# A change to a kernel

A Trainium2 kernel in raw Bass. Each change is traced through the code before it is run; then its result is given, and at the end why.

## The inputs

From the reference program:

~~~python
D_MODEL = 2048
BATCH = 1
SEQ = 512
DEPTH = 1
DEC_BATCH = 1
DEC_SEQ = 64
PAST_LEN = 512
CHUNK = 64
HEAD_DIM = 64
N_HEADS_A = D_MODEL // (2 * HEAD_DIM)
N_KV_A = max(1, N_HEADS_A // 8)
Q_PER_KV = N_HEADS_A // N_KV_A
N_HEADS_B = D_MODEL // (2 * HEAD_DIM)
WINDOW = 128
WIN_CHUNKS = WINDOW // CHUNK
ROPE_THETA = 10000.0
D_FF = 4 * D_MODEL
D_PLE = 256
Q_BLOCK = 128
LN_EPS = 1e-5
ATTN_SCALE = HEAD_DIM ** -0.5
D_A = N_HEADS_A * HEAD_DIM
D_KV_A = N_KV_A * HEAD_DIM
D_B = N_HEADS_B * HEAD_DIM
D_MIX = D_A + D_B
D_IN = D_A + 2 * D_KV_A + 3 * D_B + N_HEADS_B
SPLITS = (D_A, D_A + D_KV_A, D_A + 2 * D_KV_A, D_A + 2 * D_KV_A + D_B,
          D_A + 2 * D_KV_A + 2 * D_B, D_A + 2 * D_KV_A + 3 * D_B)
DEEPNORM_ALPHA = (2.0 * DEPTH) ** 0.25
DEEPNORM_BETA = (8.0 * DEPTH) ** -0.25
kernel_name = "hybrid_swa_sink_fox_stream_step"
_drawn_inputs = setup_inputs
def setup_inputs(seed: int = 0) -> dict:
    key = jax.random.key(seed)
    ks = jax.random.split(key, 24)
    n = jax.random.normal
    f32 = jnp.float32
    swa_len = min(WINDOW, PAST_LEN)
    return {
        "x_prompt": n(ks[0], (BATCH, SEQ, D_MODEL), f32),
        "x_sample": n(ks[1], (DEC_BATCH, DEC_SEQ, D_MODEL), f32),
        "p_prompt": n(ks[2], (DEPTH, BATCH, SEQ, D_PLE), f32),
        "p_sample": n(ks[3], (DEPTH, DEC_BATCH, DEC_SEQ, D_PLE), f32),
        "cache_swa_k": n(ks[4], (DEPTH, DEC_BATCH, swa_len, N_KV_A, HEAD_DIM), f32),
        "cache_swa_v": n(ks[5], (DEPTH, DEC_BATCH, swa_len, N_KV_A, HEAD_DIM), f32),
        "cache_fox_k": n(ks[6], (DEPTH, DEC_BATCH, PAST_LEN, N_HEADS_B, HEAD_DIM), f32),
        "cache_fox_v": n(ks[7], (DEPTH, DEC_BATCH, PAST_LEN, N_HEADS_B, HEAD_DIM), f32),
        "cache_fox_logf": jax.nn.log_sigmoid(3.0 + n(ks[8], (DEPTH, DEC_BATCH, PAST_LEN, N_HEADS_B), f32)),
        "ln0_g": 1.0 + 0.02 * n(ks[9], (D_MODEL,), f32),
        "ln0_b": 0.02 * n(ks[10], (D_MODEL,), f32),
        "w_in": n(ks[11], (DEPTH, D_MODEL, D_IN), f32) * D_MODEL ** -0.5,
        "b_f": 3.0 + 0.5 * n(ks[12], (DEPTH, N_HEADS_B), f32),
        "sinks": n(ks[13], (DEPTH, N_HEADS_A), f32),
        "w_o": n(ks[14], (DEPTH, D_MIX, D_MODEL), f32) * (D_MIX ** -0.5 * DEEPNORM_BETA),
        "ln1_g": 1.0 + 0.02 * n(ks[15], (DEPTH, D_MODEL), f32),
        "ln1_b": 0.02 * n(ks[16], (DEPTH, D_MODEL), f32),
        "w_up": n(ks[17], (DEPTH, D_MODEL, D_FF), f32) * D_MODEL ** -0.5,
        "w_down": n(ks[18], (DEPTH, D_FF, D_MODEL), f32) * (D_FF ** -0.5 * DEEPNORM_BETA),
        "ln2_g": 1.0 + 0.02 * n(ks[19], (DEPTH, D_MODEL), f32),
        "ln2_b": 0.02 * n(ks[20], (DEPTH, D_MODEL), f32),
        "w_pg": n(ks[21], (DEPTH, D_MODEL, D_MODEL), f32) * D_MODEL ** -0.5,
        "b_pg": 0.02 * n(ks[22], (DEPTH, D_MODEL), f32),
        "w_pe": n(ks[23], (DEPTH, D_PLE, D_MODEL), f32) * D_PLE ** -0.5,
    }
def setup_inputs(seed=0):
    import zlib
    import numpy as np
    out = dict(_drawn_inputs(seed))
    spreads = {}
    factors = {'cache_fox_logf': 64.0,
     'ln0_g': 2.766,
     'sinks': 44.536,
     'ln1_g': 2.931,
     'ln1_b': 3.098,
     'ln2_g': 9.548,
     'ln2_b': 9.408,
     'b_pg': 64.0,
     'cache_fox_k': 3.13,
     'cache_fox_v': 4.035,
     'ln0_b': 4.527}
    for name, (base, spread) in spreads.items():
        noise = np.random.default_rng([zlib.crc32(name.encode()), seed]).standard_normal(out[name].shape)
        drawn = base * np.exp(spread * noise) if base else spread * noise
        out[name] = __import__('jax').numpy.asarray(drawn.astype(out[name].dtype))
    for name, factor in factors.items():
        out[name] = (out[name] * factor).astype(out[name].dtype)
    return out
~~~

## The kernel

This version passes the check below. Parts that the changes do not touch are left out, as marked.

~~~python
import concourse.bass as bass
from concourse import mybir
from contextlib import ExitStack
D = 2048
PROMPT, SAMPLE = 512, 64
TOK = PROMPT + SAMPLE
HALF = TOK // 2
KT = D // 128
PAST = 512
WIN = 128
PAD = 16
PAIRS = 8
FF_BLOCKS = 16
EPS = 1e-5
ALPHA = 2.0 ** 0.25
SCALE = 0.125
NEG = -(2.0 ** 100)
RING = 4
U_KV = 0
U_QA = U_KV + 6
U_FOX = U_QA + 2 * PAIRS
U_O = U_FOX + 6 * PAIRS
U_MLP = U_O + 2 * KT
U_PE = U_MLP + 12
U_PG = U_PE + 4
UNITS = U_PG + 2 * KT
STREAMED = 16 * FF_BLOCKS - 12
T_KV = 0
T_QA = T_KV + 3
T_FOX = T_QA + PAIRS
T_O = T_FOX + 3 * PAIRS
T_MLP = T_O + KT
T_PE = T_MLP + 6
T_PG = T_PE + KT
IN_MISC = {T_KV: 1024, T_KV + 1: 0, T_MLP + 2: 0, T_MLP + 3: 1024, T_PG + 2: 0, T_PG + 3: 1024}
FF_PAIRS = 2 * FF_BLOCKS
FIRST_PAIR = 3
UPS = FF_PAIRS - FIRST_PAIR
CHUNKS = 8
DOWNS = 4 * CHUNKS
BATCHES = UPS + DOWNS
P1, P2, P6, P5, P7, P3, P4 = range(7)
ORDER = (P1, P2, P6, P5, P7, P3, P4)
EDGE_UP = (P1, P2, P3, P6, P5, P7, P4)
FIRST_DOWN = (P1, P2, P3, P4, P6, P5, P7)
PRODUCTS = 7 * BATCHES
SOURCE = {P1: 0, P2: 1, P6: 0, P5: 2, P7: 2, P3: 1, P4: 3}
SAVED = {P1: 0, P2: 1, P3: 2, P6: 3, P5: 4, P7: 5, P4: 6}
REGION = {P1: 1, P2: 3, P3: 0, P4: 2, P6: 4, P5: 5, P7: 6}
LATE = FF_PAIRS - 2
TEMP = {P6: 0, P5: 1, P7: 2, P4: 3}
LAST_UP = 7 * UPS
def ring_slot(u):
    return u % RING if u < U_PE else (u + 3) % RING
def ring_turn(u):
    return u // RING + 1 if u < U_PE else (U_PE - ring_slot(u) + RING - 1) // RING + (u - U_PE) // RING + 1
def edge(n):
    return n == UPS - 1
def order(n):
    return EDGE_UP if edge(n) else FIRST_DOWN if n == UPS else ORDER
def batch_of(g):
    return g // 7, order(g // 7)[g % 7]
def place(n, s):
    return 7 * n + order(n).index(s)
def sums_needed(n, s):
    if edge(n) or n == UPS:
        return {P5: 1, P6: 2, P3: 3, P7: 4}.get(s, 0)
    return {P5: 1, P6: 2, P7: 3, P3: 4}.get(s, 0)
STEPS = 10
SLOTS = STEPS + 4
SWA_FIRST = 15
SWA_SLOTS = {c: c - SWA_FIRST for c in range(SWA_FIRST, SWA_FIRST + SLOTS + 1)}
SPLIT_AT = (11, 13)
# ... lines 74 to 79 stand in the diff
F_SUM = F_G + TOK
F_ALL = TOK + PAST
F_HI = F_X
F_LO = F_HI + F_ALL
F_NHI = F_LO + F_ALL
F_NLO = F_SUM + F_ALL
F_C = F_NLO + F_ALL
F_ONE = F_C + PAST
N_CONSTS = 9
CACHE_COL = TOK
P_COLS = PAST + SAMPLE
SINK_A, SINK_B = 1, 258
LAST_SLOTS = {4: [0], 5: [1, 2], **{c: [c - 3] for c in range(6, 13)}, 13: [10, 11], 14: [12, 13]}
LAST_READY = 10
def lin(const, i, step):
    return const if i is None else i * step + const
class Chain:
    def __init__(self, eng, sem):
        self.eng, self.sem, self.n, self.i, self.step, self.start = eng, sem, 0, None, 0, 0
    def add(self, ins):
        ins.then_inc(self.sem, 1)
        self.n += 1
        return ins
    def wait(self, back=0):
        self.eng.wait_ge(self.sem, lin(self.n - back, self.i, self.step))
    def enter(self, i, step):
        self.i, self.step, self.start = i, step, self.n
    def leave(self, count):
        assert self.n - self.start == self.step, (self.n - self.start, self.step)
        self.n, self.i = self.start + self.step * count, None
class Ahead:
    def __init__(self, split):
        self.split, self.next, self.limit = split, 0, U_PE
    def upto(self, u, i=None, du=0):
        while self.next <= min(u, self.limit - 1):
            self.split(self.next, i, du)
            self.next += 1
    def leave(self, count, du):
        self.next += du * (count - 1)
def feature_tile(tensor, kt):
    if isinstance(kt, int):
        return tensor[:, kt, :]
    return tensor[:, bass.ds(kt, 1), :].rearrange("p o t -> p (o t)")
def halves(ap):
    return ap.rearrange("p (a b) -> p a b", a=2)
def freed(n):
    return n % 2, n // 2 + 2
LEAD = 8
ROWS_0 = ((0, 128), (128, 128), (256, 128), (384, 128), (512, 64))
ROWS_1 = ((0, 128), (128, 128), (256, 32), (288, 128), (416, 128), (544, 32))
LN_PARTS = ((0, ROWS_0, 0, 3), (0, ROWS_0, 3, 5), (1, ROWS_1, 0, 3), (1, ROWS_1, 3, 6), (2, ROWS_0, 0, 5))
def ln_tokens(p):
    L, rows, a, b = LN_PARTS[p]
    return rows[a][0], rows[b - 1][0] + rows[b - 1][1]
def half_order():
    return [(c, 0) for c in range(LEAD)] + [(c, 1) for c in range(LEAD)] + [(c, None) for c in range(LEAD, KT)]
def half_unit(u, c, h):
    if h == 0:
        return u + min(1 + c // 2, 3)
    return u + 1 + c // 2 if h is None else u + 4 if c == LEAD - 2 else u
def tokens_of(h):
    return slice(0, TOK) if h is None else slice(HALF * h, HALF * h + HALF)
def step_of(s):
    return (s % 2, s // 2)
def span(kind, j):
    head, qt = step_of(j)
    if kind == "swa":
        keys = 128 if qt == 0 else 256 if qt < 4 else WIN + SAMPLE
        return 512 * (j % 2) + (SINK_A if head == 0 else SINK_B - keys), 1 + keys
    return (512 * (j % 2), 128 * (qt + 1)) if qt < 4 else (0, PAST + SAMPLE)
def turn_width(kind, qt):
    if kind == "swa":
        return 128 if qt == 0 else 256 if qt < 4 else 128
    return 128 * (qt + 1) if qt < 4 else 5 * SAMPLE
def build(nc, t):
    f32, f32r = mybir.dt.float32, mybir.dt.float32r
    ACT, ALU = mybir.ActivationFunctionType, mybir.AluOpType
    AX = mybir.AxisListType.X
    outer = ExitStack()
    with outer:
        def sb(name, shape, dt=f32, scope=outer):
            return scope.enter_context(nc.sbuf_tensor(name, shape, dt))
        def sem(name):
            return outer.enter_context(nc.semaphore(name))
        ident_r = sb("ident_r", [128, 128], f32r)
        ident = ident_r.bitcast(f32)
        mean_w = sb("mean_w", [128, 1])
        cols = sb("cols", [128, 7 * KT])
        stat = sb("stat", [128, 3, 3])
        mv = sb("mv", [128, 6, 2])
        lnv = sb("lnv", [128, 6, 6])
        sb("pad", [128, PAD])
        ring = ExitStack()
        w_raw = sb("w_raw", [128, RING, 1024], f32, ring)
        w_hi = sb("w_hi", [128, RING, 1024], f32r, ring)
# ... lines 175 to 184 stand in the diff
        stage_r = sb("stage_r", [128, 7, HALF], f32r, spare)
        spare.close()
        ring.close()
        raw = [[sb(f"raw0_{q}", [128, 1024]) for q in range(4)], [None] * 4]
        o_hi, o_lo = [None] * 3, [None] * 3
        for part, o in (("hi", o_hi), ("lo", o_lo)):
            o[2] = sb(f"o_{part}2", [128, 1024], f32r)
            raw[1][0 if part == "hi" else 1] = sb("raw1_0" if part == "hi" else "raw1_1", [128, 1024])
            o[0] = sb(f"o_{part}0", [128, 1024], f32r)
            o[1] = sb(f"o_{part}1", [128, 1024], f32r)
        for q in (2, 3):
            raw[1][q] = sb(f"raw1_{q}", [128, 1024])
        lower = ExitStack()
        dop = sb("dop", [128, 7, 2, 8, HALF], f32r, lower)
        acc = sb("acc", [128, KT, TOK], f32, lower)
        lower.close()
        x_hi = sb("x_hi", [128, KT, TOK], f32r, lower)
        x_lo = sb("x_lo", [128, KT, TOK], f32r, lower)
        early = ExitStack()
        st = sb("st", [128, 2, TOK], f32, early)
        SH, WK = st[:, 0, :], st[:, 1, :]
        tri_r = sb("tri_r", [128, 128], f32r, early)
        tri_f = sb("tri_f", [128, 128], f32, early)
        swa = ExitStack()
        sums = sb("sums", [128, 2, TOK], f32, swa)
        S1, S2 = sums[:, 0, :], sums[:, 1, :]
        swa.close()
        sq1 = sb("sq1", [128, 2, TOK], f32r, swa)
        win_r = sb("win_r", [128, 256], f32r, swa)
        sinks = sb("sinks", [128, 2 * PAIRS], f32, swa)
        sk1 = sb("sk1", [128, 2, TOK + WIN], f32r, swa)
        sk2 = sb("sk2", [128, 2, TOK + WIN], f32r, swa)
        sv = sb("sv", [128, 6, 128], f32, swa)
        cos_t = sb("cos_t", [128, TOK], f32, swa)
        sin_t = sb("sin_t", [128, TOK], f32, swa)
        win_f = sb("win_f", [128, 256], f32, swa)
        ident_f = sb("ident_f", [128, 128], f32, swa)
        bst0 = sb("bst0", [128, 5, 24], f32, swa)
        bf = sb("bf", [16, 1], f32, swa)
        z_t = sb("z_t", [128, TOK], f32, swa)
        rot = sb("rot", [128, TOK], f32, swa)
        rot2 = sb("rot2", [128, TOK], f32, swa)
        k_rot = sb("k_rot", [128, TOK], f32, swa)
# ... lines 228 to 233 stand in the diff
        fq2 = sb("fq2", [128, 2, TOK], f32r, fox)
        fv = sb("fv", [128, 5, 128], f32, fox)
        f_p = sb("f_p", [128, 4, P_COLS], f32, fox)
        v_t = sb("v_t", [128, TOK], f32, fox)
        k_t = sb("k_t", [128, TOK], f32, fox)
        c_t = sb("c_t", [128, PAST], f32, fox)
        fk1 = sb("fk1", [128, 2, TOK], f32r, fox)
# ... lines 241 to 246 stand in the diff
        t_f = sb("t_f", [128, 8, 4, 2, HALF], f32, mlp)
        mlp.close()
        t_r = sb("t_r", [128, 8, 4, 2, HALF], f32r, mlp)
        c_blk = sb("c_blk", [128, 4, HALF], f32, mlp)
        f_blk = sb("f_blk", [128, 8, HALF], f32, mlp)
        c_two = sb("c_two", [128, 4, HALF], f32, mlp)
        mlp.close()
        sb("t_below", [128, 8, 4, 2, HALF], f32, mlp)
        sb("c_below", [128, 4, HALF], f32, mlp)
        f_blk_r = sb("f_blk_r", [128, 8, HALF], f32r, mlp)
        mlp.close()
        late = ExitStack()
        early_p = ExitStack()
        p_hi = sb("p_hi", [128, 2, TOK], f32r, late)
        pe_a = sb("pe_a", [128, 2, TOK], f32, late)
        p_lo = sb("p_lo", [128, 2, TOK], f32r, late)
        pe_b = sb("pe_b", [128, 2, TOK], f32, late)
        p_raw = sb("p_raw", [128, 2, TOK], f32, early_p)
        early_p.close()
        ln2_rows = sb("ln2_rows", [128, 2, TOK], f32, late)
        pe_c = sb("pe_c", [128, KT - 4, TOK], f32, late)
        bst2 = sb("bst2", [128, 5, 24], f32, late)
        late.close()
        lower.close()
        MEANS = (S1, ln1_rows[:, 0, :], ln2_rows[:, 0, :])
        ROOTS = (SH, ln1_rows[:, 1, :], ln2_rows[:, 1, :])
        def pe_out(k):
            return pe_a[:, k, :] if k < 2 else pe_b[:, k - 2, :] if k < 4 else pe_c[:, k - 4, :]
        hid_saved_at = nc.dram_tensor("hid_operands", [7, 128, 2, FF_PAIRS, HALF], f32, kind="Internal").ap()
        h_at = nc.dram_tensor("h_rows", [128, KT, TOK], f32, kind="Internal").ap()
        tiles_ps = [outer.enter_context(nc.psum_tensor(f"tile{k}", [128, 2, 512], f32)) for k in range(2)]
        misc = outer.enter_context(nc.psum_tensor("misc", [128, 2048], f32))
        scores_ps, turn_ps, out_ps = misc[:, 0:1024], misc[:, 1024:1536], misc[:, 1536:2048]
        def misc_halves(first):
            return misc[:, first:first + 1024].rearrange("p (a b) -> p a b", a=2)[:, :, 0:HALF]
        def stat_bank(i):
            k = i % 8 if i < 12 else (5, 7, 1, 3)[i % 4]
            return tiles_ps[k // 2][:, k % 2, :] if k < 4 else misc[:, 512 * (k - 4):512 * (k - 4) + 512]
        def stat_group(i):
            return (i // 3, i % 3) if i < 12 else ((i - 12) // 2, 3 + i % 2)
        def stat_before(i):
            return i - 8 if i < 12 else (5, 7, 9, 11)[i - 12] if i < 16 else i - 4
        def ln_bank(p, what):
            if p == 4:
                return misc[:, 1024 * what:1024 * what + TOK]
            a, b = ln_tokens(p)
            first = (1024, 0)[what] + 512 * (p % 2)
            return misc[:, first:first + b - a]
        def tile_ps(n):
            return misc_halves(IN_MISC[n]) if n in IN_MISC else tiles_ps[n % 2][:, :, 0:HALF]
        x_landed = [[sem(f"x_landed{k}_{h}") for k in range(4)] for h in range(2)]
        consts, cols_landed = sem("consts"), sem("cols_landed")
        settled = sem("settled")
        w_landed = [sem(f"w_landed{k}") for k in range(RING)]
        w_hi_done = sem("w_hi_done")
        w_split = sem("w_split")
        units_begun = sem("units_begun")
        tile_done = sem("tile_done")
        tile_free = [sem(f"tile_free{k}") for k in range(2)]
        masks = sem("masks")
        zeroed_p, zeroed_v = sem("zeroed_p"), sem("zeroed_v")
# ... lines 308 to 329 left out
        turned = sem("turned")
        turn_out = sem("turn_out")
        weighed = sem("weighed")
# ... lines 333 to 363 left out
        def sink_col(pair, head, i, dp):
            if i is None:
                return sinks[:, 2 * pair + head:2 * pair + head + 1].to_broadcast([128, 2])
            return sinks[:, bass.ds(i * (2 * dp) + (2 * pair + head), 1)].to_broadcast([128, 2])
        def sink_places(head):
            at = (SINK_A, SINK_B)[head]
# ... lines 370 to 459 left out
        def _(pe):
# ... lines 461 to 494 left out
            def half_quad(n, u, L, x_gen, widths=(128,) * 4, between=None):
# ... lines 496 to 498 left out
                for c, h in half_order():
# ... lines 500 to 509 left out
                    for j, width in enumerate(widths):
                        at = 512 * (c % 2) + 128 * j
                        ins = products(tile_ps(n + j)[0:width], w_hi[:, slot, at:at + width], w_lo[:, slot, at:at + width],
# ... lines 513 to 516 left out
            def quad(n, u, x_gen, widths=(128,) * 4):
# ... lines 518 to 520 left out
                for c in range(KT):
# ... lines 522 to 525 left out
                    for j, width in enumerate(widths):
                        at = 512 * (c % 2) + 128 * j
                        ins = products(tile_ps(n + j)[0:width], w_hi[:, slot, at:at + width], w_lo[:, slot, at:at + width],
# ... lines 529 to 651 left out
                        ins = nc.tensor.matmul(ln_bank(p, what)[:, first:first + n], v.to_broadcast([n, 128]), eye[0:n, 0:n],
                                               start=True, stop=True)
                    ins.then_inc(ln_spread, 1)
            def attend(kind, j, pair, i=None, dp=0):
                g0, dg = STEPS * pair, STEPS * dp
                q1, k1, k2 = (sq1, sk1, sk2) if kind == "swa" else (fq1, fk1, fk2)
                p, pt = (s_p, s_pt) if kind == "swa" else (f_p, f_pt)
                if j < STEPS:
                    head, qt = step_of(j)
                    if j == 0:
                        pe.wait_ge(out_free, lin(2 * pair + 1, i, 2 * dp))
                        if kind == "swa":
                            pe.wait_ge(sinks_set, lin(pair + 1, i, dp))
                    both = kind == "fox" and qt == 4
                    pe.wait_ge(exp_done, lin(g0 + j + (2 if both else 1), i, dg))
                    lhs = slice(128 * qt, 128 * qt + 128) if qt < 4 else slice(TOK - 128, TOK)
                    ins = None
                    def score(at, width, ka, kb, key, mask=None):
                        dst = scores_ps[:, at:at + width]
                        qb = q1 if kind == "swa" else fq2
                        nc.tensor.matmul(dst, q1[:, head, lhs], ka[:, head, key:key + width], start=True, stop=False)
                        last = nc.tensor.matmul(dst, qb[:, head, lhs], kb[:, head, key:key + width], start=False,
                                                stop=mask is None)
                        if mask is not None:
                            m, mw = mask
                            last = nc.tensor.matmul(scores_ps[:, at + width - mw:at + width], ident_r[:, :], m,
                                                    start=False, stop=True)
                        return last
                    at = 512 * (j % 2)
                    if kind == "swa":
                        at = span(kind, j)[0] + (1 if head == 0 else 0)
                        if qt == 0:
                            ins = score(at, 128, k1, k2, 0, (win_r[:, 128:256], 128))
                        elif qt < 4:
                            ins = score(at, 256, k1, k2, 128 * (qt - 1), (win_r[:, :], 256))
                        else:
                            score(at, 128, k1, k2, CACHE_COL)
                            ins = score(at + WIN, SAMPLE, k1, k2, PROMPT)
                    else:
                        if qt < 4:
                            ins = score(at, 128 * (qt + 1), k1, k2, 0, (tri_r[:, :], 128))
                        else:
                            score(0, PAST, fc1, fc2, 0)
                            ins = score(512, SAMPLE, k1, k2, PROMPT, (tri_r[:, 64:128], SAMPLE))
                    ins.then_inc(scored, 1)
                if 3 <= j <= STEPS + 2:
                    s = j - 3
                    head, qt = step_of(s)
                    pe.wait_ge(normed, lin(g0 + s + 1, i, dg))
                    pe.wait_ge(turn_out, lin(g0 + s + 1, i, dg))
                    if qt == 4 and i is not None:
                        settle(pe)
                    cols_ = key_cols(kind, qt, head)
                    for k, col in enumerate(cols_):
                        if qt < 4:
                            ins = nc.tensor.transpose(turn_ps[:, 128 * k:128 * k + 128], p[:, s % 4, col:col + 128], ident[:, :])
                        else:
                            keys = SAMPLE if k == len(cols_) - 1 else 128
# ... lines 710 to 719 stand in the diff
                        pe.wait_ge(cv_landed, lin(16 * (pair - PAIRS) + 16, i, 16 * dp))
                    width = 128 if qt < 4 else SAMPLE
                    dst = out_ps[:, 128 * qt:128 * qt + 128] if qt < 4 else scores_ps[:, 512 - SAMPLE:512]
                    vals = value_tiles(kind, qt)
                    for k, (vt, at) in enumerate(vals):
                        keys = SAMPLE if qt == 4 and k == len(vals) - 1 else 128
# ... lines 726 to 732 stand in the diff
            def key_cols(kind, qt, head):
                if kind == "swa":
                    first = 1 - head
                    return [first] if qt == 0 else [first, first + 128]
                return [128 * k for k in range(qt + 1)]
            def value_tiles(kind, qt):
                if kind == "swa":
                    return [(sv, 0)] if qt == 0 else [(sv, qt - 1), (sv, qt)] if qt < 4 else [(sv, 5), (sv, 4)]
                return [(fv, k) for k in range(qt + 1)] if qt < 4 else [(c_v, k) for k in range(4)] + [(fv, 4)]
            def turn_values(src):
                for k in range(4):
                    nc.tensor.transpose(scores_ps[:, 128 * k:128 * k + 128], src[:, 128 * k:128 * k + 128], ident[:, :])
                return nc.tensor.transpose(scores_ps[0:64, 512:640], src[:, 512:576], ident[:, :])
            ln_turn(0, 16)
            pe.wait_ge(zeroed_v, 2)
            ln_broadcast(0, ident_f)
            def second_spread(c, h):
                if (c, h) == (2, 0):
                    ln_turn(16, 20)
                if (c, h) == (6, 0):
                    ln_broadcast(1, ident_f)
            half_quad(T_KV, U_KV, 0, 0, (128, 128, 16, 128), between=second_spread)
            def swa_between(c, pair, i=None, dp=0):
                if pair:
                    swa_rest(c, pair - 1, i, dp)
                if c == SWA_FIRST:
                    pe.wait_ge(op_dve, lin(OP_KV + 2 * pair + 2, i, 2 * dp))
                if c >= SWA_FIRST:
                    attend("swa", SWA_SLOTS[c], pair, i, dp)
            def swa_rest(c, pair, i=None, dp=0):
                if SWA_SLOTS.get(KT + c, SLOTS) < SLOTS:
                    attend("swa", SWA_SLOTS[KT + c], pair, i, dp)
            def swa_keys_ready():
                pe.wait_ge(op_dve, OP_KV)
                pe.wait_ge(op_pool, OP_KV)
                pe.wait_ge(zeroed_p, ZERO_SWA)
                pe.wait_ge(sv_ready, 2)
                pe.wait_ge(masks, 3)
                pe.wait_ge(consts, 16 * N_CONSTS)
            def first_between(c):
                if c == 2:
                    pe.wait_ge(va_out, 1)
                    turn_values(va_t).then_inc(va_turned, 1)
                if c == SWA_FIRST:
                    swa_keys_ready()
                if c >= SWA_FIRST:
                    swa_between(c, 0)
            tile(T_QA + 1, U_QA + 2, between=first_between)
            for q in range(2, 8):
                tile(T_QA + q, U_QA + 2 * q, between=lambda c, q=q: swa_between(c, q - 1))
            def fox_between(c, q, i=None, dp=0, slots=FOX_SLOTS):
                pair = PAIRS + q
                if c == 2:
                    wait_freed(pe, T_FOX + 3 * q, i, 3 * dp)
                    pe.wait_ge(exp_done, lin(STEPS * pair + 2, i, STEPS * dp))
                    pe.wait_ge(out_free, lin(2 * pair + 1, i, 2 * dp))
                    turn_values(v_t).then_inc(v_turned, 1)
                if c == min(slots):
# ... lines 791 to 795 left out
                for j in slots.get(c, ()):
                    attend("fox", j, pair, i, dp)
# ... lines 798 to 861 left out
                    if groups < 20:
                        if groups == 0:
                            pe.wait_ge(down_evac, 7 * DOWNS)
                        ln_group(groups)
                        ln_group(groups + 1)
                        groups += 2
                if u == 2:
                    ln_broadcast(4, ident)
            quad(T_PG, U_PG, 3)
            for k in range(4, KT):
                tile(T_PG + k, U_PG + 2 * k)
        @block.scalar
        def _(act):
            def copy(out, in_, scale=1.0, func=ACT.Copy):
                return nc.scalar.activation(out, in_, func, scale=scale)
            def split(u, i, du):
                act.wait_ge(w_landed[ring_slot(u)], lin(16 * ring_turn(u), i, 4 * du))
                act.wait_ge(units_begun, lin(u + 1, i, du))
                if u == U_PE + 1:
                    act.wait_ge(prod_done, PRODUCTS)
                copy(w_hi[:, ring_slot(u), :], w_raw[:, ring_slot(u), :]).then_inc(w_hi_done, 1)
            ahead = Ahead(split)
            def ln_square(L, c, src):
                act.wait_ge(ln_cent, c + KT * (L - 1) + 1)
                act.wait_ge(ln_s2, c + KT * (L - 1) + 1)
                nc.scalar.activation(WK, src, ACT.Square).then_inc(ln_sq, 1)
            def ln_root(p):
                L, rows, a, b = LN_PARTS[p]
                if a == 0:
                    nc.scalar.activation(lnv[:, 5, :], lnv[:, 4, :], ACT.Sqrt)
                act.wait_ge(ln_var, p + 1)
                nc.scalar.activation(lnv[:, 2, a:b], lnv[:, 1, a:b], ACT.Sqrt).then_inc(ln_sd, 1)
            def ln_mean(p):
                act.wait_ge(ln_spread, 2 * p + 1)
                a, b = ln_tokens(p)
                copy(MEANS[LN_PARTS[p][0]][:, a:b], ln_bank(p, 0)).then_inc(ln_mu, 1)
            def ln_apply_halves(L, u, between):
                for c, h in half_order():
                    between(c, h)
                    if c % 2 == 0:
                        ahead.upto(half_unit(u, c, h))
                    half, at = h == 0, tokens_of(h)
                    act.wait_ge(half_mul if half else ln_mul, (LEAD if half else KT) * L + c + 1)
                    g, b = 2 * L * KT + c, (2 * L + 1) * KT + c
                    nc.scalar.activation(acc[:, c, at], acc[:, c, at], ACT.Identity, bias=cols[:, b:b + 1],
                                         scale=cols[:, g:g + 1]).then_inc(half_h if half else ln_h, 1)
                    act.wait_ge(half_h if half else ln_h, (LEAD if half else KT) * L + c + 1)
                    copy(x_hi[:, c, at], acc[:, c, at]).then_inc(half_hi if half else x_hi_done, 1)
            def ln_apply(L, gen, u, first=0, last=KT):
                for c in range(first, last):
                    if c % 2 == 0:
                        ahead.upto(u + 1 + c // 2)
                    act.wait_ge(ln_mul, KT * L + c + 1)
                    g, b = 2 * L * KT + c, (2 * L + 1) * KT + c
                    nc.scalar.activation(acc[:, c, :], acc[:, c, :], ACT.Identity, bias=cols[:, b:b + 1],
                                         scale=cols[:, g:g + 1]).then_inc(ln_h, 1)
                    act.wait_ge(ln_h, KT * L + c + 1)
                    copy(x_hi[:, c, :], acc[:, c, :]).then_inc(x_hi_done, 1)
# ... lines 920 to 932 stand in the diff
                    act.wait_ge(turned, lin(g0 + 2 + max(0, j - 3), i, dg))
                    at, width = span(kind, j)
# ... lines 935 to 940 stand in the diff
                    dst = feature_tile(acc, kt)
                    if j == 12:
                        copy(dst[:, 0:PROMPT], out_ps[:, :]).then_inc(out_free, 1)
                    else:
                        copy(dst[:, PROMPT:TOK], scores_ps[:, 512 - SAMPLE:512]).then_inc(out_free, 1)
                        if kind == "swa" and (i is not None or pair < PAIRS - 1):
                            sinks_in(pair + 1, i, dp)
            def sinks_in(pair, i=None, dp=0):
                copy(sink_places(0), sink_col(pair, 0, i, dp))
                copy(sink_places(1), sink_col(pair, 1, i, dp)).then_inc(sinks_set, 1)
            act.sem_inc(exp_done, 2)
            act.sem_inc(turn_out, 1)
            act.sem_inc(out_free, 1)
            act.dma_start(cols[:, :], t["cols"]).then_inc(cols_landed, 16)
            FURTHER = ((cos_t[:, :], "cos"), (sin_t[:, :], "sin"), (win_f[:, :], "win"), (tri_f[:, :], "tri"), (sinks[:, :], "sinks"),
                       (bf[:, :], "bf"), (ck_t[:, :], "swa_ck"), (cv_t[:, :], "swa_cv_t"), (sv[:, 5, :], "swa_cv"))
            act.wait_ge(ident_landed, 16)
            act.wait_ge(zeroed_v, 2)
            ln_root(0)
            ahead.upto(1)
            ln_mean(0)
            def second_first(c, h):
                if (c, h) == (6, 0):
                    ln_root(1)
                if (c, h) == (0, 1):
                    ln_mean(1)
                if h is None:
                    for dst, name in FURTHER[c - LEAD::KT - LEAD]:
                        act.dma_start(dst, t[name]).then_inc(consts, 16)
            act.wait_ge(cols_landed, 16)
            ln_apply_halves(0, U_KV, second_first)
            act.wait_ge(consts, 16 * N_CONSTS)
            copy(ident_r[:, :], ident_f[:, :]).then_inc(masks, 1)
            copy(tri_r[:, :], tri_f[:, :]).then_inc(masks, 1)
            copy(win_r[:, :], win_f[:, :]).then_inc(masks, 1)
            def window(dst, src, n):
                copy(dst[0:64, 0, n[0]:n[1]], src[0:64, :], SCALE if dst is sq1 else 1.0).then_inc(op_act, 1)
                copy(dst[64:128, 1, n[0]:n[1]], src[64:128, :], SCALE if dst is sq1 else 1.0).then_inc(op_act, 1)
            window(sk1, ck_t, (CACHE_COL, CACHE_COL + WIN))
            act.wait_ge(tile_done, 1)
            copy(halves(z_t[:, :]), tile_ps(T_KV)).then_inc(z_ready, 1)
            act.wait_ge(tile_done, 2)
            copy(halves(va_t[:, :]), tile_ps(T_KV + 1)).then_inc(va_out, 1)
            ahead.upto(U_KV + 9)
            def query_tile(att, i=None, dp=0):
                act.wait_ge(tile_done, lin(T_QA + att + 1, i, dp))
                act.wait_ge(turned_z, lin(5 * att + 5, i, 5 * dp))
                copy(halves(z_t[:, :]), tile_ps(T_QA + att)).then_inc(z_ready, 1)
            query_tile(0)
            act.wait_ge(rot_ready, 1)
            window(sk1, k_rot, (0, TOK))
            act.wait_ge(f_arg, 1)
            nc.scalar.activation(f_tmp[:, F_E:F_E + TOK], f_tmp[:, F_X:F_X + TOK], ACT.Exp, scale=-1.0).then_inc(f_exp, 1)
            act.wait_ge(va_turned, 1)
            copy(sv[:, 0:4, :], scores_ps[:, 0:512].rearrange("p (a b) -> p a b", a=4)).then_inc(sv_ready, 1)
            copy(sv[0:64, 4, :], scores_ps[0:64, 512:640]).then_inc(sv_ready, 1)
            act.wait_ge(sv_ready, 2)
            sinks_in(0)
# ... lines 999 to 1003 left out
            def gates(k):
                if k == 39:
                    act.wait_ge(f_sum, 1)
                    copy(f_tmp.bitcast(f32r)[:, F_HI:F_HI + TOK + PAST], f_tmp[:, F_SUM:F_SUM + TOK + PAST]).then_inc(f_hi, 1)
            def swa_part(c, att, i=None, dp=0):
# ... lines 1009 to 1012 left out
                if c == QUERY_HI_AT and att:
                    act.wait_ge(rot_ready, lin(att + 2, i, dp))
                    act.wait_ge(scored, lin(STEPS * att, i, STEPS * dp))
# ... lines 1016 to 1018 left out
            def swa_pair(q, att, i=None, dp=0):
                for c in range(KT):
                    if att == 3 and SWA_SLOTS.get(KT + c) == 12:
# ... lines 1022 to 1033 left out
            def own(dst, src, n, scale=1.0):
                copy(dst[0:64, 0, 0:n], src[0], scale).then_inc(op_act, 1)
                copy(dst[64:128, 1, 0:n], src[1], scale).then_inc(op_act, 1)
            def fox_queries(att, i=None, dp=0):
                act.wait_ge(tile_done, lin(T_FOX + 3 * att + 3, i, 3 * dp))
                ps = tile_ps(T_FOX + 3 * att + 2)
                copy(halves(fq1[0:64, 0, :]), ps[0:64], SCALE).then_inc(op_act, 1)
                copy(halves(fq1[64:128, 1, :]), ps[64:128], SCALE).then_inc(op_act, 1)
            def fox_values(att, i=None, dp=0):
                act.wait_ge(v_turned, lin(att + 1, i, dp))
                copy(fv[:, 0:4, :], scores_ps[:, 0:512].rearrange("p (a b) -> p a b", a=4)).then_inc(fv_ready, 1)
                copy(fv[0:64, 4, :], scores_ps[0:64, 512:640]).then_inc(fv_ready, 1)
            def operand_high(c):
# ... lines 1047 to 1051 left out
                copy(x_hi[:, c, :], acc[:, c, :]).then_inc(x_hi_done, 1)
            def fox_pair(q, att, i=None, dp=0):
                for c in range(3 * KT):
# ... lines 1055 to 1061 left out
                    if att is not None:
# ... lines 1063 to 1066 left out
                        for j in FOX_SLOTS.get(c, ()) if c != 46 else (SLOTS,):
                            attend("fox", j, PAIRS + att, i, dp)
                    if q is not None:
                        if c == 17:
# ... lines 1071 to 1073 left out
                            copy(halves(v_t[:, :]), tile_ps(T_FOX + 3 * q)).then_inc(tile_free[(T_FOX + 3 * q) % 2], 1)
                        if c == 33:
# ... lines 1076 to 1078 left out
                            copy(halves(k_t[:, :]), tile_ps(T_FOX + 3 * q + 1))\
# ... lines 1080 to 1096 left out
            for k in range(KT):
# ... lines 1098 to 1103 left out
                for j in LAST_SLOTS.get(k, ()):
                    attend("fox", j, 2 * PAIRS - 1)
            attend("fox", SLOTS, 2 * PAIRS - 1)
# ... lines 1107 to 1124 left out
            def temps_hi(k):
                act.wait_ge(temp_made, 4 * k + 4)
                copy(t_r[:, k, :, 0, :], t_f[:, k, :, 1, :]).then_inc(temp_hi, 1)
# ... lines 1128 to 1131 left out
            def operand_hi(g):
# ... lines 1133 to 1137 left out
                copy(o_hi[g % 3][:, :], raw[n % 2][SOURCE[s]][:, :]).then_inc(op_hi_done, 1)
            def take(n, s):
                k = ({P1: 1, P3: 0, P4: 2} if edge(n) else {P1: 1, P6: 0, P5: 3, P4: 2}).get(s)
# ... lines 1141 to 1145 left out
                copy(hidden_blk(n)[:, k, :], bank_of(n, s)).then_inc(evac[s], 1)
# ... lines 1147 to 1176 left out
            def operands_hi(v):
                act.wait_ge(f_made, 4 * v + 4)
                act.wait_ge(square_done, v + 1)
                if v >= LATE:
# ... lines 1181 to 1185 left out
                    for first, n, x in late_staging(v, 0):
                        ins = copy(x, f_blk[:, 1 + first:1 + first + n, :])
                    ins.then_inc(f_hi_done, 1)
                    return
                if v == 0:
                    act.wait_ge(ln_mul, 2 * KT)
                    copy(stage_r[:, :, :], f_blk[:, 1:8, :]).then_inc(f_hi_done, 1)
# ... lines 1193 to 1197 left out
                copy(staging(x_hi), f_blk[:, 1:8, :]).then_inc(f_hi_done, 1)
# ... lines 1199 to 1263 left out
            for n in range(UPS, BATCHES):
                for k in range(7):
                    down_slot(n, k)
                    if 7 * n + k == PRODUCTS - 20:
                        act.wait_ge(p_landed, 16)
                        copy(p_hi[:, :, :], p_raw[:, :, :]).then_inc(p_hi_done, 1)
# ... lines 1270 to 1272 left out
            for n in range(T_PE, T_PE + KT):
                ahead.upto(U_PE + (n - T_PE) // 4 + 2)
                act.wait_ge(tile_done, n + 1)
                copy(halves(pe_out(n - T_PE)), tile_ps(n)).then_inc(tile_free[n % 2], 1)
# ... lines 1277 to 1295 left out
        def _(dve):
# ... lines 1297 to 1395 left out
            def attend(kind, j, pair, i=None, dp=0):
                g0, dg = STEPS * pair, STEPS * dp
                p = s_p if kind == "swa" else f_p
                if j < STEPS:
                    dve.wait_ge(scored, lin(g0 + j + 1, i, dg))
                    at, width = span(kind, j)
                    V.reduce_max(stat[:, j % 3, 0:1], scores_ps[:, at:at + width], AX, negate=True).then_inc(negmax, 1)
                if 1 <= j <= STEPS:
                    s = (j - 1) % 3
                    dve.wait_ge(exp_done, lin(g0 + j + 2, i, dg))
                    at, width = span(kind, j - 1)
                    chain.add(V.reciprocal(stat[:, s, 2:3], stat[:, s, 1:2]))
                    chain.wait()
                    row = p[:, (j - 1) % 4, 0:width]
# ... lines 1410 to 1491 left out
            def gates(k):
# ... lines 1493 to 1501 left out
                quarter = {21: 0, 23: 1, 24: 2, 25: 3}.get(k)
# ... lines 1503 to 1563 left out
            with dve.Fori(0, 2) as i:
                chain.enter(i, 2 * STEPS)
# ... lines 1566 to 1577 left out
            def fox_pair(q, att, i=None, dp=0):
                n0, dn, df = T_FOX + 3 * (q or 0), 3 * dp, 6 * dp
                for c in range(3 * KT):
# ... lines 1581 to 1585 left out
                    if att is not None:
                        if c == 0:
                            fox_queries(att, i, dp)
                        for j in FOX_SLOTS.get(c, ()):
                            attend("fox", j, PAIRS + att, i, dp)
# ... lines 1591 to 1599 left out
            with dve.Fori(0, 3) as i:
                chain.enter(i, 2 * STEPS)
# ... lines 1602 to 1616 left out
            for k in range(KT):
# ... lines 1618 to 1621 left out
                for j in LAST_SLOTS.get(k, ()):
                    attend("fox", j, 2 * PAIRS - 1)
# ... lines 1624 to 1745 left out
            def take_down(n, s):
# ... lines 1747 to 1749 left out
                scaled = {P1: [(0, 0)], P6: [(0, 1)], P5: [(1, 1)], P4: [(1, 0)]}.get(s, []) if c == 0 else []
                if m == 0:
                    parts = {P5: [(0, 1), (1, 1)], P7: [(1, 0), (1, 1)]}.get(s, parts)
                    scaled = {P1: [(0, 0)], P3: [(0, 1)], P4: [(1, 0)], P5: [(1, 1)]}.get(s, [])
# ... lines 1754 to 1905 left out
        def _(pool):
# ... lines 1907 to 1919 left out
            pool.sem_inc(turned, 2)
            pool.sem_inc(weighed, 2)
# ... lines 1922 to 1959 left out
            def fox_pair(q, att, i=None, dp=0):
# ... lines 1961 to 1963 left out
                if att is not None:
                    duplicate(fq2, TOK, [(fq2[0:64, 0, :], fq1[0:64, 0, :]), (fq2[64:128, 1, :], fq1[64:128, 1, :])],
                              OP_FOX_A + 6 * att + 4, i, df)
                    pool.wait_ge(weighed, lin(2 + STEPS * (PAIRS + att), i, STEPS * dp))
                    if i is not None:
                        settle(pool)
                    pool.dma_start(c_v[:, :, :], dram(t["cv"], att, 1, dp).rearrange("o p k c -> p (o k) c")).then_inc(cv_landed, 16)
# ... lines 1971 to 1981 left out
                pool.wait_ge(scored, lin(STEPS * (PAIRS + q), i, STEPS * dp))
                if i is not None:
                    settle(pool)
                if q == 0:
                    pool.wait_ge(out_free, 1 + 2 * PAIRS)
                    pool.wait_ge(weighed, 2 + STEPS * PAIRS)
                    zeros(ZERO_SWA + 4, other_halves(fq2))
                for dst, name in ((fq2, "rows_q"), (fk2, "rows_k"), (fc2, "rows_c")):
                    for head, at in ((0, 64), (1, 0)):
                        pool.dma_start(dst[at:at + 4, head, :].bitcast(f32),
                                       dram(t[name], 2 * q + head, 1, 2 * dp).rearrange("o r c -> (o r) c"))\
# ... lines 1993 to 2094 left out
def kernel(x_prompt, x_sample, p_prompt, p_sample, cache_swa_k, cache_swa_v, cache_fox_k, cache_fox_v, cache_fox_logf,
# ... lines 2096 to 2111 left out
    fox = np.stack([units(vb).reshape(8, 2, 128, 1024), units(kb).reshape(8, 2, 128, 1024), units(qb).reshape(8, 2, 128, 1024)], 1)
# ... lines 2113 to 2119 left out
    parts = [quads(first), units(qa[:, 128:]), fox.reshape(48, 128, 1024), duo, units(wo[:, 256:]), up[0]]
# ... lines 2121 to 2150 left out
    t = {k[3:]: nc.dram_tensor(k, v.shape, f32, kind="ExternalInput").ap() for k, v in data.items()}
    t.update({k: nc.dram_tensor(f"out_{k}", v, f32, kind="ExternalOutput").ap() for k, v in outs.items()})
    t.update({k: nc.dram_tensor(k, v, f32, kind="Internal").ap() for k, v in scratch.items()})
# ... lines 2154 to 2167 left out
~~~

## The check

Each version is built for the chip and then run in the instruction-level simulator with its race detector on. The run must end, and the outputs must be finite and agree with the reference within bounds. A version can fail by a data race, a semaphore race, a deadlock, NaN or inf, wrong values, a read of memory that it has not written, or a refusal by the build. The simulator fills memory that was never written with NaN and refuses most reads of bytes that still belong to an earlier tile. The race detector takes semaphore waits and drains, with what follows from them, as order. Queue order serves between TensorE's matmuls and transposes, except in the row-tile case below; on another engine it does not order a compute instruction's write after an earlier compute instruction's read, whatever the distance. It also counts as data races, when nothing orders them, two engines on one PSUM bank and 32-partition quadrant, reads included; two matmuls from different row tiles of one tiling mode into one bank and quadrant; and two Pool instructions in which different Q7 cores both read or both write the same 16 partitions, the cores being counted from each operand's start partition. A wait on an engine's compute instruction covers its earlier compute instructions. Most reads of SBUF or PSUM bytes last written under another tensor's name are refused, padding included.

## Change 1, to the kernel above

~~~diff
--- before.py
+++ after.py
@@ -74,6 +74,7 @@
 FIRST_SPLIT_AT = (11, 15)
 FOX_SPLIT_AT = (0, 8, 16, 24, 32, 40)
 FIRST_FOX_SPLIT_AT = (11, 13, 27, 29, 35, 43)
+VALUES_AT = {7: (0, 1), 11: (2, 3), 13: (4,)}
 TURN_AT, ROTATE_AT, QUERY_HI_AT, QUERY_LO_AT = 2, 7, 10, 11
 FOX_SLOTS = {5 + 3 * j: [j] for j in range(SLOTS)}
 F_X, F_M, F_E, F_W, F_L, F_D, F_R, F_G = (TOK * k for k in range(2, 10))
@@ -175,10 +176,8 @@
         w_lo = sb("w_lo", [128, RING, 1024], f32r, ring)
         spare = ExitStack()
         s_p = sb("s_p", [128, 4, 2 * 128 + 1], f32, spare)
-        s_pt = sb("s_pt", [128, 2, 256], f32, spare)
         spare.close()
-        f_pt = sb("f_pt", [128, 2, 512], f32, spare)
-        c_v = sb("c_v", [128, 4, 128], f32, spare)
+        f_pt = sb("f_pt", [128, 4, 512], f32, spare)
         spare.close()
         ln1_rows = sb("ln1_rows", [128, 2, TOK], f32, spare)
         spare.close()
@@ -228,6 +227,7 @@
         va_t = sb("va_t", [128, TOK], f32, swa)
         ck_t = sb("ck_t", [128, WIN], f32, swa)
         cv_t = sb("cv_t", [128, WIN], f32, swa)
+        s_pt = sb("s_pt", [128, 4, 256], f32, swa)
         swa.close()
         fox = ExitStack()
         fq1 = sb("fq1", [128, 2, TOK], f32r, fox)
@@ -241,6 +241,7 @@
         fk2 = sb("fk2", [128, 2, TOK], f32r, fox)
         fc1 = sb("fc1", [128, 2, PAST], f32r, fox)
         fc2 = sb("fc2", [128, 2, PAST], f32r, fox)
+        c_v = sb("c_v", [128, 4, 128], f32, fox)
         fox.close()
         early.close()
         mlp = ExitStack()
@@ -710,10 +711,8 @@
                             ins = nc.tensor.transpose(turn_ps[0:keys, 64 * k:64 * k + 64], p[64:128, s % 4, col:col + keys],
                                                       ident[64:128, 64:128])
                     ins.then_inc(turned, 1)
-                if j >= 5 and j % 2 == 1:
-                    s = j - 4
-                    qt = step_of(s)[1]
-                    pe.wait_ge(turn_out, lin(g0 + s + 2, i, dg))
+                for qt in VALUES_AT.get(j, ()):
+                    pe.wait_ge(turn_out, lin(g0 + 2 * qt + 3, i, dg))
                     if qt == 4:
                         pe.wait_ge(exp_done, lin(g0 + STEPS + 2, i, dg))
                     if qt == 4 and kind == "fox":
@@ -726,7 +725,7 @@
                         for head in range(2):
                             rows = slice(64 * head, 64 * head + 64)
                             ins = nc.tensor.matmul(dst[rows], vt[0:keys, at, rows],
-                                                   pt[0:keys, head, width * k:width * k + width],
+                                                   pt[0:keys, (2 * qt + head) % 4, width * k:width * k + width],
                                                    start=k == 0, stop=k == len(vals) - 1)
                             if k == len(vals) - 1:
                                 ins.then_inc(weighed, 1)
@@ -920,13 +919,6 @@
             def attend(kind, j, pair, i=None, dp=0):
                 g0, dg = STEPS * pair, STEPS * dp
                 p, pt = (s_p, s_pt) if kind == "swa" else (f_p, f_pt)
-                if 3 <= j <= STEPS + 2:
-                    s = j - 3
-                    head, qt = step_of(s)
-                    act.wait_ge(turned, lin(g0 + s + 3, i, dg))
-                    act.wait_ge(weighed, lin(g0 + s + 1, i, dg))
-                    width = turn_width(kind, qt)
-                    copy(pt[:, s % 2, 0:width], turn_ps[:, 0:width]).then_inc(turn_out, 1)
                 if j < STEPS:
                     head, qt = step_of(j)
                     act.wait_ge(negmax, lin(g0 + j + 1, i, dg))
@@ -935,6 +927,13 @@
                     s = j % 3
                     nc.scalar.activation(p[:, j % 4, 0:width], scores_ps[:, at:at + width], ACT.Exp,
                                          bias=stat[:, s, 0:1], scale=1.0, accum_out=stat[:, s, 1:2]).then_inc(exp_done, 1)
+                if 3 <= j <= STEPS + 2:
+                    s = j - 3
+                    head, qt = step_of(s)
+                    act.wait_ge(turned, lin(g0 + s + 3, i, dg))
+                    act.wait_ge(weighed, lin(g0 + (2 if s < 4 else s - 1), i, dg))
+                    width = turn_width(kind, qt)
+                    copy(pt[:, s % 4, 0:width], turn_ps[:, 0:width]).then_inc(turn_out, 1)
                 if j in (12, 14):
                     act.wait_ge(weighed, lin(g0 + 2 + (8 if j == 12 else 10), i, dg))
                     kt = lin(pair, i, dp)
~~~

### Trace

1. The hunks, in order.
 - `VALUES_AT = {7: (0, 1), 11: (2, 3), 13: (4,)}` is new: at which slot the PE weighs the values of each `qt`.
 - `s_pt` and `c_v` leave `spare`. `f_pt` grows from 2 to 4 slots.
 - `s_pt`, now 4 slots, goes last in the `swa` scope.
 - `c_v` goes last in the `fox` scope.
 - The PE's values part iterates over `VALUES_AT`, waiting on `turn_out`.
 - The values matmul reads `pt` slot `(2 * qt + head) % 4`.
 - The old Act copy of `turn_ps` into `pt` is removed from before the exp.
 - It returns after the exp, with slot `s % 4` and a new `weighed` threshold.

2. Does `spare` still fit under `lower`? The ring is 3 x 16384 = 49152 bytes. `raw` and `o_*` are fourteen tensors of 4096 bytes, 57344 in all, so `spare` has 8192 bytes before `lower`. The new `f_pt` is 4 x 512 x 4 = 8192, an exact fit; `s_p` is 4112, `ln1_rows` 4608 and `stage_r` 8064. Nothing reaches `x_hi`.

3. Does `early` still fit under `acc`? `acc` begins at `lower` + 129024 (`dop` is 7 x 2 x 8 x 288 x 4). `x_hi` and `x_lo` take 73728, leaving 55296. `st` and the two `tri` tensors take 5632. The fox tensors end at 45056, and `c_v` makes that 47104. The sum is 52736, so it fits with 2560 to spare.

4. `turn_out` counts. It starts at 1 (`act.sem_inc(turn_out, 1)`), and copy s raises it to g0+s+2. Weighing `qt` needs copies 2qt and 2qt+1, so g0+2qt+3, which is the value waited for. Slot 7 needs copy 3 (Act slot 6), slot 11 needs copy 7 (Act slot 10), and slot 13 needs copy 9 (Act slot 12). All come from earlier Act slots.

5. `weighed` counts. It starts at 2, and each `qt` adds two. Copy s=4 overwrites slot 0, last read by `qt` 0 head 0, the first increment: the wait is 3. Copy 5 waits for 4, copy 6 for 5, and copy 9 for 8 (`qt` 2 head 1, slot 1). Copies 0 to 3 wait for g0+2, the whole previous pair. Each wait covers the slot's reader exactly.

6. Can the two engines lock? Copy 4 runs in Act slot 7 and needs PE slot 7's values; those need copy 3, and the transpose of s=4 also needs only copy 3. Copy 8 runs in Act slot 11 and needs PE slot 11, which needs copy 7. The exp of slot j needs score j, which the PE issues before its transposes and values, and score j needs exp j-2 (j-1 for fox `qt` 4). Act's j=12 wait for weighed 10 is met by PE slot 11, and its j=14 wait for 12 by slot 13. There is no cycle, and `LAST_SLOTS` keeps the same slot order.

7. Is exp j now ahead of the read of `p[:, j % 4]` that it overwrites? Its old reader is transpose j-4. The retained `act.wait_ge(turned, lin(g0 + 2 + max(0, j - 3), i, dg))` asks for transposes through j-4. Closed by that line.

8. PSUM. Values of `qt` 0 to 3 go to `out_ps` after the slot-0 `out_free` wait; Act reads them after weighed 10. `turn_ps` alternates between PE and Act through `turned` and `turn_out`. `qt` 4 writes `scores_ps[:, 448:512]` only after `exp_done` g0+12, which is exp 9. Separate banks or waits cover these accesses.

9. `f_pt` over `s_p`: the first `f_pt` write is fox copy 0, after `turned` for pair 8. PE transposes complete in order, so the swa reads of `s_p` are over. The read widths of `f_pt` lie inside `turn_width`.

10. What does the new `s_pt` lie over? Offsets in `swa`, with `bf` padded to 32 bytes:
 - `sq1` 0, `win_r` 4608, `sinks` 5632, `sk1` 5696, `sk2` 11328, `sv` 16960.
 - `cos_t` 20032, `sin_t` 22336, `win_f` 24640, `ident_f` 25664, `bst0` 26176, `bf` 26656.
 - `z_t` 26688, `rot` 28992, `rot2` 31296, `k_rot` 33600, `va_t` 35904, `ck_t` 38208, `cv_t` 38720, end 39232.
 - So `s_pt` is 39232 to 43328.

 Offsets in `fox`: `fq2` 4608, `fv` 9216, `f_p` 11776, `v_t` 20992, `k_t` 23296, `c_t` 25600, `fk1` 27648, `fk2` 32256, `fc1` 36864 to 40960, `fc2` 40960 to 45056. Slots 0 and 1 of `s_pt` lie in `fc1` head 1. Slots 1 to 3 lie in `fc2` head 0 and the start of head 1. Before the change, `fc2` lay beyond every swa tensor, and `fc1` lay only over `va_t`, `ck_t` and `cv_t`, which are dead early.

11. Are the regular fox writes into `fc1` and `fc2` late enough? `rows_c` is sent after `pool.wait_ge(weighed, 2 + STEPS * PAIRS)` for q=0, so after every swa value product. The per-pair cache conversions share buffers with the previous pair's scores at j=8, 9 (c=29, 32). They should therefore come after swa pair 7, whose last slot is c=13 of the second fox tile. Their own lines are left out.

12. Are the zero fills late enough? The operands have half-filled tiles: `own` fills `[0:64, 0]` and `[64:128, 1]`, and the four row DMAs do not fill the rest. The printed fill is `zeros(ZERO_SWA + 4, other_halves(fq2))`, straight after the weighed wait. Its index leaves four earlier Pool fills beyond `ZERO_SWA`. `rows_q`, `rows_k` and `rows_c` go into `fq2`, `fk2` and `fc2`, and two fills each for `fk2` and `fc2` would make exactly four.

13. Those earlier fills precede the only printed Pool wait for all swa value products. `fq2` needed a wait on the swa reads because it lies over `win_r`, `sinks` and `sk1`. `fc2` needed no such wait in the old layout. The hunks change no Pool line, so no wait is added for the new overlap. A fill of `fc2[64:128, 0, :]` would then meet Act's writes and the PE's reads of `s_pt` on partitions 64 to 127. Even `scored` at 80 only says pair 7's scores are done; its copies and value products run on to slot 13.

14. The lines that place those fills are left out, so an earlier wait that orders them is possible. If they ran well before the swa pairs, `s_pt` writes would destroy the zeros, and a later `fc2` read would meet bytes under another name. With nothing ordering Pool against Act, the race is met first.

15. `c_v` at 45056 to 47104 lies over no swa tensor. Its DMA keeps its `weighed` wait, and `t_f` comes after the whole attention. Operands stay in SBUF for the PE and Act, so they are legal.

16. The handshake and the space hold. The open risk is the new overlap of `s_pt` with `fc2`, whose initial fills were free to run during swa attention. The forecast is a data race there, with a pass if unseen lines order those fills after the last swa product.

Verdict before the run: it fails with a data race (chance of passing: 39 in 100).

### Result

The version failed with a data race.

~~~text
RaceCondition: Single-core race (core 0)
WRITE(fc2) without proper synchronization with prior op READ(s_pt) which is PE instruction #1678, but this WRITE is only synchronized with PE instructions through #1676.
Prior Instruction I-2973 :  PE Matmult wait:S[turn_out]>=69 out=[dt.float32@misc_set+1920:[[2048, 64], [1, 128]]] in=[dt.float32@s_pt_set+512:[[1024, 128], [1, 128]], dt.float32@sv_set+256:[[768, 128], [1, 64]]] start_tensor_calc=True stop_tensor_calc=False tile_size=(128, 64) tile_position=(0, 0) 
Current Instruction I-31282 :  PL Memset wait:S[zeroed_p]>=4 out=[dt.float32@fc2_set+65536:[[1024, 64], [1, 512]]] mode=Const constant=0  update:S[zeroed_p]++1
~~~

## Trying a fix

Step 13 found it: the Memset zeroes `fc2[64:128, 0, :]`, ordered after PE only through #1676, while #1678, the head 0 value product behind `turn_out` 69 (pair 6, `qt` 3), reads `s_pt`. `s_pt` must leave the zeroed bytes; waiting there would not protect zeros from pair 7's copies.

~~~diff
--- before.py
+++ after.py
@@ -228,4 +228,5 @@
         ck_t = sb("ck_t", [128, WIN], f32, swa)
         cv_t = sb("cv_t", [128, WIN], f32, swa)
+        sb("below_s_pt", [128, 1456], f32, swa)
         s_pt = sb("s_pt", [128, 4, 256], f32, swa)
         swa.close()
~~~

The 5824 spacer bytes move `s_pt` from 39232 to 45056, where `fc2` ends; it ends at 49152. With 5632 below it, that is 54784 of the 55296 bytes under `acc`. Only `c_v` of the fox tensors now shares its bytes, and its first DMA waits for `weighed` 82, all swa value products. No count changes. The remaining risk is a second fault in the new slot handshake, or in left-out lines, that the first race hid. Chance of passing: 77 in 100.

The patched version passed the check.

The run confirms that the fault is gone and that the new slot handshake passes; the patched version was not run on a chip. The patch cures the overlap without adding a wait, and the slots and moves of change 1 stay. It costs 5824 spacer bytes and leaves 512 under `acc`. "waiting there would not protect zeros" is too strong: a wait for `weighed` 82, as before the fill of `fq2`, would also cover pair 7. Whether that wait could stand at the early fill without a deadlock is not shown, because Pool's lines around it are left out.

## Why change 1 failed

The deciding rule is the check's: a write needs a wait or a drain that orders it after an earlier read of the same bytes by another engine. Before the change `s_pt` stood in `spare` and `swa` ended at 39232, short of `fc2` at 40960, so the early fill was safe.

The kernel can go wrong on a chip too: the Trainium skill's page "Trainium Architecture — The Big Picture" calls unsynchronized concurrent access to the same memory a real hazard, and zeros could replace softmax weights.

The trace in hindsight. Steps 10, 12 and 13 decided it: the offsets, the early `fc2` fill, and the lack of an added wait. The message settles step 14's doubt: the unseen lines do not order that fill after the reads, and the reader is in pair 6, not only in pair 7.

Step 13 is false in "the only printed Pool wait for all swa value products": the `c_v` wait, `2 + STEPS * (PAIRS + att)` at `att` 0, is also 82. The conclusion stands, because neither orders this fill.

Step 5 is false in "Each wait covers the slot's reader exactly". Copies 0, 2 and 3 wait for the whole previous pair, which is more than the last reader of their slots. The waits are still sufficient.

Step 12's "the four row DMAs" is a wrong count: the printed loop sends six DMAs of four rows each per fox pair. They still leave most of the other halves unfilled, so its conclusion stands.

Step 14's "With nothing ordering Pool against Act" is unproven: the fill is ordered after some PE work, so an unseen wait exists, and what it orders on Act is not shown.

Steps 12 and 14 rested on left-out Pool lines, and step 11 partly on the left-out cache conversion lines. The pass of the patched version, which keeps the slots and waits, agrees with steps 4 to 7 apart from that word "exactly", and the space sums of steps 2 and 3 recount correctly.

To carry over. When a buffer moves into a scope whose space a later scope reuses, list every later tensor over its bytes and check when that tensor's first writes, zero fills included, may run. A fill that needed no wait on earlier readers, because nothing of theirs lay beneath it, can become a race.
